# A change to a kernel

A Trainium2 kernel in Tile. Each change is traced through the code before it is run; then its result is given, and at the end why.

## The inputs

From the reference program:

~~~python
D_MODEL = 1024
BATCH = 1
SEQ = 2048
DEPTH = 1
N_ATTN_HEADS = 8
HEAD_DIM = 64
ATTN_WIDTH = N_ATTN_HEADS * HEAD_DIM
DILATED_PATTERNS = ((128, 1), (512, 4), (2048, 16))
SPAN = 128
MAX_DILATION = 16
PAD_MULT = MAX_DILATION * SPAN
LRU_WIDTH = D_MODEL // 2
N_LRU_BLOCKS = 8
LRU_BLOCK = LRU_WIDTH // N_LRU_BLOCKS
CONV_WIDTH = 4
LRU_C = 8.0
MIX_WIDTH = ATTN_WIDTH + LRU_WIDTH
IN_WIDTH = 3 * ATTN_WIDTH + 2 * LRU_WIDTH
D_FF = 4 * D_MODEL
NORM_EPS = 1e-6
kernel_name = "hybrid_dilated_attn_rglru_block"
_drawn_inputs = setup_inputs
def setup_inputs(seed: int = 0) -> dict:
    key = jax.random.key(seed)
    ks = jax.random.split(key, 20)
    f32 = jnp.float32
    def gain(k):
        return 1.0 + 0.05 * jax.random.normal(k, (DEPTH, D_MODEL), f32)
    u = jax.random.uniform(ks[10], (DEPTH, LRU_WIDTH), f32, 0.9, 0.999)
    a0 = u ** (1.0 / LRU_C)
    lru_lambda = jnp.log(a0) - jnp.log1p(-a0)
    return {
        "x": jax.random.normal(ks[0], (BATCH, SEQ, D_MODEL), f32),
        "mix_norm_pre": gain(ks[1]),
        "mix_norm_post": gain(ks[2]),
        "mlp_norm_pre": gain(ks[3]),
        "mlp_norm_post": gain(ks[4]),
        "w_in": jax.random.normal(ks[5], (DEPTH, D_MODEL, IN_WIDTH), f32) * D_MODEL ** -0.5,
        "conv_w": jax.random.normal(ks[6], (DEPTH, CONV_WIDTH, LRU_WIDTH), f32) * CONV_WIDTH ** -0.5,
        "conv_b": 0.01 * jax.random.normal(ks[7], (DEPTH, LRU_WIDTH), f32),
        "w_rgate": jax.random.normal(ks[8], (DEPTH, N_LRU_BLOCKS, LRU_BLOCK, LRU_BLOCK), f32) * LRU_BLOCK ** -0.5,
        "b_rgate": 0.01 * jax.random.normal(ks[9], (DEPTH, LRU_WIDTH), f32),
        "w_igate": jax.random.normal(ks[11], (DEPTH, N_LRU_BLOCKS, LRU_BLOCK, LRU_BLOCK), f32) * LRU_BLOCK ** -0.5,
        "b_igate": 0.01 * jax.random.normal(ks[12], (DEPTH, LRU_WIDTH), f32),
        "lru_lambda": lru_lambda,
        "w_out": jax.random.normal(ks[13], (DEPTH, MIX_WIDTH, D_MODEL), f32) * MIX_WIDTH ** -0.5,
        "w_ff_in": jax.random.normal(ks[14], (DEPTH, D_MODEL, D_FF), f32) * D_MODEL ** -0.5,
        "w_ff_out": jax.random.normal(ks[15], (DEPTH, D_FF, D_MODEL), f32) * D_FF ** -0.5,
    }
def setup_inputs(seed=0):
    import zlib
    import numpy as np
    out = dict(_drawn_inputs(seed))
    spreads = {}
    factors = {'b_rgate': 30.511, 'b_igate': 23.993}
    for name, (base, spread) in spreads.items():
        noise = np.random.default_rng([zlib.crc32(name.encode()), seed]).standard_normal(out[name].shape)
        drawn = base * np.exp(spread * noise) if base else spread * noise
        out[name] = __import__('jax').numpy.asarray(drawn.astype(out[name].dtype))
    for name, factor in factors.items():
        out[name] = (out[name] * factor).astype(out[name].dtype)
    return out
~~~

## The kernel

This version passes the check below. Parts that the changes do not touch are left out, as marked.

~~~python
import collections
import contextlib
import numpy as np
import concourse.bass as bass
import concourse.tile as tile
from concourse import mybir
F32 = mybir.dt.float32
F32R = mybir.dt.float32r
AF = mybir.ActivationFunctionType
ALU = mybir.AluOpType
PSUM = bass.MemoryType.PSUM
DRAM = bass.MemoryType.DRAM
P = 128
S = 2048
D = 1024
KT = D // P
TB = 512
NTB = S // TB
HD = 64
NP = 4
NQ = S // P
DFF = 4096
HT = 1024
FT = DFF // P
FC = 2
NC = 4
MR = P // NC
NBH = HT // TB
NQH = HT // P
SQ2PI = 0.7978845608028654
EPS = 1e-6
NEG = -1.0e30
def f32(ap):
    return ap.bitcast(F32)
def by_residue(ap):
    return ap.rearrange("p (c m) -> p c m", c=NC)
def in_time(ap):
    return ap.rearrange("p (m c) -> p c m", c=NC)
def split(nc, hi, lo, src, lo_eng=None):
    return (nc.scalar.copy(out=hi, in_=src),
            (lo_eng or nc.vector).tensor_tensor(out=lo, in0=src, in1=f32(hi), op=ALU.subtract))
def rsqrt_mean(nc, pool, ss, k, name, eps, e=None):
    v = e or nc.vector
    ms = pool.tile([P, k], F32, tag="rs_ms", bufs=2, name=f"ms_{name}")
    sd = pool.tile([P, k], F32, tag="rs_sd", bufs=2, name=f"sd_{name}")
    r0 = pool.tile([P, k], F32, tag="rs_r0", bufs=2, name=f"r0_{name}")
    t = pool.tile([P, k], F32, tag="rs_t", bufs=2, name=f"t_{name}")
    r = pool.tile([P, k], F32, tag="rs_r", bufs=4, name=f"r_{name}")
# ... lines 49 to 62 left out
def sumsq(nc, p, acc, src, name):
    junk = p.tile([P, src.shape[-1]], mybir.dt.bfloat16, tag="junk", bufs=1, name=f"junk_{name}")
    nc.scalar.activation(out=junk, in_=src, func=AF.Square, accum_out=acc)
class Project:
    def __init__(self, tc, p, pa, pl, bank, cst, scr, x, xT, g1, w_in):
        self.tc, self.nc, self.p, self.pa, self.bank, self.cst, self.scr = tc, tc.nc, p, pa, bank, cst, scr
        self.x, self.xT, self.w_in, self.pl, self.norm, self.ahead = x, xT, w_in, pl, {}, {}
        self.h, self.bc, self.lo = [None] * NBH, [None] * NBH, tc.nc.gpsimd
        self.g1 = p.tile([P, KT], F32, tag="g1", name="g1_sb")
        self.g1_d = g1
    def load_ahead(self, hf, ct):
        self.ahead[hf, ct] = self.load_w(hf, ct)
    def load_w(self, hf, ct, lo_eng=None, px=None):
        if (hf, ct) in self.ahead:
            return self.ahead.pop((hf, ct))
        nc, p = self.nc, px or self.p
        hi = p.tile([P, KT, P], F32R, tag="wH", bufs=4 if px else 2, name=f"wH{hf}_{ct}")
        lo = p.tile([P, KT, P], F32R, tag="wL", bufs=4 if px else 2, name=f"wL{hf}_{ct}")
        for half in range(2):
            k0 = half * (KT // 2)
            raw = (px or self.pa).tile([P, KT // 2, P], F32, tag="wraw", bufs=6 if px else 2, name=f"wraw{hf}_{ct}_{half}")
            nc.sync.dma_start(out=raw, in_=self.w_in[ct, :, k0:k0 + KT // 2, :])
            split(nc, hi[:, k0:k0 + KT // 2, :], lo[:, k0:k0 + KT // 2, :], raw, lo_eng=lo_eng or self.lo)
        return hi, lo
    def load_start(self, ct, px):
        nc, p = self.nc, px
        hi = p.tile([P, KT, P], F32R, tag="wH", bufs=4, name=f"wH0_{ct}")
        lo = p.tile([P, KT, P], F32R, tag="wL", bufs=4, name=f"wL0_{ct}")
        raws = [p.tile([P, KT // 2, P], F32, tag="wraw", bufs=6, name=f"wraw0_{ct}_{i}") for i in range(2)]
        jobs = list(START)
        def weights(k):
            while jobs and jobs[0][0] <= k:
                _, k0, k1 = jobs.pop(0)
                raw = raws[k0 // (KT // 2)][:, k0 % (KT // 2):k0 % (KT // 2) + k1 - k0, :]
                nc.sync.dma_start(out=raw, in_=self.w_in[ct, :, k0:k1, :])
                split(nc, hi[:, k0:k1, :], lo[:, k0:k1, :], raw)
        self.load_x(0, px, weights)
        return hi, lo
    def load_norm(self, tb, px=None):
# ... lines 102 to 105 left out
        ss = p.tile([P, 2, n], F32, tag="ss", bufs=2, name=f"ss{tb}")
        for j in range(n):
            for i in range(parts):
                if px:
                    t = px.tile([P, D], F32, tag="xn", bufs=4, name=f"xn{tb}_{j}")
                else:
                    t = self.pa.tile([P, TB], F32, tag="t512", bufs=3, name=f"xn{tb}_{j}_{i}")
# ... lines 113 to 117 left out
    def load_x(self, tb, px=None, also=None):
        nc, p = self.nc, self.p
        cs = slice(tb * TB, (tb + 1) * TB)
        row = []
        b = tb % NBH
        for k in range(KT):
            if k < KT - SH:
                raw = p.tile([P, TB], F32, tag=f"hL{b}_{k + SH}", bufs=1, name=f"xr{tb}_{k}")
            elif px and not b:
                raw = p.tile([P, TB], F32, tag=f"hL1_{k + SH - KT}", bufs=1, name=f"xr{tb}_{k}")
            elif px:
                raw = px.tile([P, TB], F32, tag="xl", bufs=2, name=f"xr{tb}_{k}")
            else:
                raw = self.pa.tile([P, TB], F32, tag="wraw", bufs=2, name=f"xr{tb}_{k}")
            nc.sync.dma_start(out=raw, in_=self.xT[k, :, cs])
            if tb == 0 and k == 0:
                nc.sync.dma_start(out=self.g1, in_=self.g1_d)
            hi = p.tile([P, TB], F32R, tag="hH", bufs=2 * KT, name=f"hH{tb}_{k}")
            lo = p.tile([P, TB], F32R, tag=f"hL{b}_{k}", bufs=1, name=f"hL{tb}_{k}")
            nc.scalar.activation(out=hi, in_=raw, func=AF.Identity, scale=self.g1[:, k:k + 1])
            nc.vector.scalar_tensor_tensor(out=lo, in0=raw, scalar=self.g1[:, k:k + 1], in1=f32(hi),
                                           op0=ALU.mult, op1=ALU.subtract)
            row.append((hi, lo))
            if also:
                also(k)
        self.h[tb % NBH] = row
    def spread_norm(self, tb):
        nc, p, r = self.nc, self.p, self.norm[tb]
        pbc = self.bank("X", f"pbc{tb}")
        for j in range(TB // P):
            dg = self.pa.tile([P, P], F32, tag="dg", bufs=2, name=f"dg{tb}_{j}")
            nc.vector.tensor_scalar(out=dg, in0=self.cst["ident"], scalar1=r[:, j:j + 1], scalar2=None, op0=ALU.mult)
            nc.tensor.matmul(pbc[:, j * P:(j + 1) * P], self.cst["ones"], dg, start=True, stop=True)
        bcast = p.tile([P, TB], F32, tag="bc", bufs=2, name=f"bc{tb}")
        nc.scalar.copy(out=bcast, in_=pbc)
        self.bc[tb % NBH] = bcast
    def product(self, hf, ct, w, b, tag="P"):
        hi, lo = w
        pe = self.nc.tensor
        z = self.bank(tag, f"z{hf}_{ct}_{b}")
        for k in range(KT):
            hh, hl = self.h[b][k]
            pe.matmul(z, hi[:, k, :], hh, start=(k == 0), stop=False)
            pe.matmul(z, hi[:, k, :], hl, start=False, stop=False)
            pe.matmul(z, lo[:, k, :], hh, start=False, stop=(k == KT - 1))
        return z
    def qkv(self, hf, pr):
        nc, p, scr = self.nc, self.p, self.scr
# ... lines 166 to 173 left out
        for kind, b in steps:
# ... lines 175 to 180 left out
                zn = self.pa.tile([P, TB], F32, tag="t512", bufs=3, name=f"zn{hf}_{ct}_{b}")
# ... lines 182 to 186 left out
                if kind < 2:
                    zh = self.pa.tile([P, TB], F32R, tag="zh", bufs=1, name=f"zh{hf}_{ct}_{b}")
                    zl = self.pa.tile([P, TB], F32R, tag="zl", bufs=1, name=f"zl{hf}_{ct}_{b}")
# ... lines 190 to 194 left out
                else:
# ... lines 196 to 199 left out
                    vs = self.pa.tile([P, TB // P, 2, 2, HD], F32R, tag="vst", bufs=1, name=f"vs{hf}_{ct}_{b}")
# ... lines 201 to 203 left out
    def recurrent_consts(self, conv_w, conv_b, w_r, b_r, w_i, b_i, lam):
        nc, p = self.nc, self.pl
        v, s, g = nc.vector, nc.scalar, nc.gpsimd
        self.cw = p.tile([P, 4, 4], F32, tag="cw", name="cw")
        nc.gpsimd.dma_start(out=self.cw, in_=conv_w)
        vec = self.vec = {}
        for nm, a in (("cb", conv_b), ("br", b_r), ("bi", b_i), ("lam", lam)):
            vec[nm] = p.tile([P, 4], F32, tag=f"vec_{nm}", name=f"vec_{nm}")
            nc.gpsimd.dma_start(out=vec[nm], in_=a)
        self.bd = {}
        for nm, a in (("r", w_r), ("i", w_i)):
            t = self.bd[nm] = p.tile([P, 4, P], F32, tag=f"bd_{nm}", name=f"bd_{nm}")
# ... lines 216 to 218 left out
        nl, ab, e, q, q2, hs = [p.tile([P, 4], F32, tag=f"sp{i}", name=f"sp{i}") for i in range(6)]
# ... lines 220 to 232 left out
        self.ncs = p.tile([P, 4], F32, tag="ncs", name="ncs")
        self.pcs = p.tile([P, 4], F32, tag="pcs", name="pcs")
# ... lines 235 to 238 left out
        self.tail = p.tile([P, 4, 3], F32, tag="tail", name="tail")
        v.memset(self.tail, 0.0)
        self.state = p.tile([P, 4], F32, tag="state", name="state")
        v.memset(self.state, 0.0)
    def recurrent(self, hf, cs, w=None, px=None):
        w = w or {k + c: self.load_w(hf, k + c, px=px) for c in cs for k in (12, 16)}
        for b in range(NBH):
            for c in cs:
                self.recurrent_block(hf, c, b, w[12 + c], w[16 + c], px)
    def recurrent_block(self, hf, c, b, wx, wg, px):
# ... lines 249 to 253 left out
        xr = p.tile([P, TB + 3], F32, tag="xr", bufs=1, name=f"xr{n}")
# ... lines 255 to 257 left out
        xc = p.tile([P, TB], F32, tag="xc", bufs=2 if p is self.pl else 1, name=f"xc{n}")
# ... lines 259 to 267 left out
        r = p.tile([P, TB], F32, tag="lr", bufs=1, name=f"r{n}")
        s.activation(out=r, in_=pr, func=AF.Tanh, scale=0.5, bias=vec["br"][:, c:c + 1])
        i = p.tile([P, TB], F32, tag="li", bufs=1, name=f"i{n}")
        s.activation(out=i, in_=pi, func=AF.Tanh, scale=0.5, bias=vec["bi"][:, c:c + 1])
        th = p.tile([P, TB], F32, tag="lt", bufs=1, name=f"th{n}")
        s.activation(out=th, in_=r, func=AF.Tanh, scale=self.pcs[:, c:c + 1], bias=self.pcs[:, c:c + 1])
        s.activation(out=r, in_=r, func=AF.Exp, scale=self.ncs[:, c:c + 1], bias=self.ncs[:, c:c + 1])
        a2 = p.tile([P, TB], F32, tag="la", bufs=1, name=f"a2{n}")
# ... lines 276 to 283 left out
        gr = p.tile([P, TB], F32, tag="gr", bufs=1, name=f"gr{n}")
        v.tensor_tensor(out=gr, in0=zg, in1=self.bc[b], op=ALU.mult)
        ge = p.tile([P, TB], F32, tag="ge", bufs=1, name=f"ge{n}")
# ... lines 287 to 294 left out
def scr_cols(t, b):
    return t[:, b * TB:(b + 1) * TB]
def twice(t):
    row, *rest = [list(x) for x in t.ap]
    return bass.AP(t.tensor, t.offset, [row, [0, 2], *rest])
def first_loads(nc, sh, scr):
    qs = sh.px.tile([P, HT], F32R, tag="w", bufs=WB, name="qs1_0")
    nc.sync.dma_start(out=f32(qs), in_=f32(scr["q"][1][0][0].rearrange("a c t -> c a t")))
    kh = sh.px.tile([P, 2 * HT], F32R, tag="r", bufs=RB, name="kh1_0")
    for x in range(2):
        nc.sync.dma_start(out=f32(kh[:, x * HT:(x + 1) * HT]), in_=f32(twice(scr["k"][x][0][0, 0])))
    return qs, kh
def attention(tc, p, bank, cst, scr, hf, mask_a_d, mask_b_d, pj, pw=None, px=None, first=None):
# ... lines 308 to 310 left out
    NK = (hf + 1) * HT
    NX = 2 * (hf + 1)
    mask_a = p.tile([P, 2 * P], F32, tag="mask_a", name=f"mask_a{hf}")
    nc.sync.dma_start(out=mask_a, in_=mask_a_d)
    mask_b = p.tile([P, NX * P], F32, tag="mask_b", name=f"mask_b{hf}")
    nc.sync.dma_start(out=mask_b, in_=mask_b_d[:, (4 - NX) * P:])
    def runs(t):
        return t.rearrange("p (i c n m) -> p i n c m", c=NC, n=4, m=MR)
    def transpose_split(blocks, dst_h, dst_l, name):
        t = bank("pT", f"pT{hf}_{name}")
        for i, blk in enumerate(blocks):
            pe.transpose(t[:, i * P:(i + 1) * P], blk, ident)
        split(nc, dst_h, dst_l, t[:, 0:len(blocks) * P])
    def across(t, i):
        a = t[:, (i - 1) * TB + 3 * MR:(i + 1) * TB]
        return bass.AP(a.tensor, a.offset, [list(a.ap[0]), [3 * P + MR, 2], [P, NC], [1, MR]])
    def probs(part, n):
        tags, bufs, n = (("thA", "tlA"), 1, n) if part == "A" else (("thB", "tlB"), 2, n)
        return [p.tile([P, (8 if hf else n) * P], F32R, tag=t, bufs=bufs, name=f"{t}{hf}") for t in tags]
    def fold(dst, o, pat, **kw):
        t = p.tile([HD, TB], F32, tag="fold", bufs=1, name="fold")
        s.copy(out=t, in_=o[HD:P, :])
        v.tensor_tensor(out=dst, in0=o[0:HD, :].rearrange(pat, **kw), in1=t.rearrange(pat, **kw), op=ALU.add)
# ... lines 334 to 338 left out
        def exps(parts=list(parts), cols=list(cols)):
            for j, (c0, w) in enumerate(parts):
                s.activation(out=sm[:, c0:c0 + w], in_=sm[:, c0:c0 + w], func=AF.Exp, scale=-1.0,
                             bias=st[:, 0, u, cols[j]:cols[j] + 1],
                             accum_out=st[:, 1, u, cols[j]:cols[j] + 1])
# ... lines 344 to 346 left out
    def head_loads(pr, u):
# ... lines 348 to 352 left out
        else:
            qs = pw.tile([P, HT], F32R, tag="w", bufs=WB, name=f"qs{n_}") if hf else p.tile([P, HT], F32R, tag="qs", bufs=2, name=f"qs{n_}")
        if given:
            kl = px.tile([P, NK], F32R, tag="r", bufs=RB, name=f"kl{n_}")
        elif px:
            kh, kl = [px.tile([P, NK], F32R, tag="r", bufs=4, name=f"k{x}{n_}") for x in "hl"]
        else:
            kh, kl = [p.tile([P, NK], F32R, tag=f"k{x}", bufs=2, name=f"k{x}{n_}") for x in "hl"]
        vb = p.tile([P, NX * NC, P], F32R, tag="vb", bufs=1 + hf, name=f"vb{n_}")
        qa = (pw or p).tile([P, HT], F32R, tag="w" if hf else "qa", bufs=WB if hf else 1, name=f"qa{n_}")
# ... lines 363 to 365 left out
        def by_runs():
            for i in range(NBH):
                v.tensor_copy(out=qa[:, i * TB:(i + 1) * TB].rearrange("p (n c m) -> p n c m", c=NC, m=MR), in_=runs(qs)[:, i])
# ... lines 369 to 385 left out
    def pair_loads(pr):
        n_ = f"{hf}_{pr}"
        st = {k: pj.tile([P, 2, 2, NQH], F32, tag=f"st{k}", bufs=2, name=f"st{k}{n_}") for k in "AB"}
        na = pj.tile([P, HT], F32, tag="na", bufs=1 + hf, name=f"na{n_}")
        nb = pj.tile([P, HT], F32, tag="nb", bufs=1 + hf, name=f"nb{n_}")
        return st, na, nb
    def values_a(pr):
        n_ = f"{hf}_{pr}"
        va = p.tile([P, NQH + hf, 2 * P], F32R, tag="va", bufs=1, name=f"va{n_}")
# ... lines 395 to 404 left out
    def units(pr):
        env = {}
        def pair_env():
            if not env:
                env["st"], env["na"], env["nb"] = pair_loads(pr)
                if not hf:
                    env["va"] = values_a(pr)
        def head(u):
            def get(rest=True):
                pair_env()
                if u not in env:
                    env["l", u] = head_loads(pr, u)
                    env[u] = next(env["l", u])
                for _ in env["l", u]:
                    if not rest:
                        break
                else:
                    if "va" not in env:
                        env["va"] = values_a(pr)
                return env[u]
            return get
        def part_a(u, b):
# ... lines 427 to 430 left out
            def scores(b2):
# ... lines 432 to 435 left out
                sm = p.tile([P, TB], F32, tag="sm", bufs=SMB[hf], name=f"sm{n_}_{n0}")
# ... lines 437 to 455 left out
            def turn(b2):
                if "p" not in loc:
                    loc["p"] = probs("A", 8)
                th, tl = loc["p"]
                sm, s0 = loc[b2]
                ts = slice(4 * b2 * P + s0, 4 * (b2 + 1) * P)
                transpose_split([sm[:, i:i + P] for i in range(s0, TB, P)], th[:, ts], tl[:, ts], f"{n_}_{b}_{b2}")
# ... lines 463 to 476 left out
        held = {}
        def part_b(u, c):
# ... lines 479 to 487 left out
            def scores(i):
# ... lines 489 to 491 left out
                if i == 0 or hf:
                    loc["s"] = (bank("S", f"SB{n_}_{c}_{i}"),
                                p.tile([P, TB], F32, tag="sm", bufs=SMB[hf], name=f"smB{n_}_{c}_{i}"))
# ... lines 495 to 506 left out
            def turn(k):
                if "p" not in loc:
                    loc["p"] = probs("B", 7 if hf else 3)
                th, tl = loc["p"]
                ts = slice(first[k], first[k] + len(groups[k]) * P)
                transpose_split([sms[i][0][:, sms[i][1] + x * P:sms[i][1] + (x + 1) * P] for x, i in groups[k]],
                                th[:, ts], tl[:, ts], f"B{n_}_{c}_{k}")
            def values():
# ... lines 515 to 528 left out
                if c % 2:
                    dst = env["nb"].rearrange("p (i c m) -> p c i m", c=NC, m=P)[row, c - 1:c + 1]
                    fold(dst, o, "p (c i m) -> p c i m", c=2, m=P)
            return [lambda i=i: scores(i) for i in range(2)], [lambda k=k: turn(k) for k in range(len(groups))], values
        todo = []
        for u in range(2):
            todo += [part_a(u, b) for b in range(NBH)] + [part_b(u, c) for c in range(NC)]
        def ending():
            return join(pr, env["st"], env["na"], env["nb"])
        return todo, ending, [head(u) for u in range(2)]
    def join(pr, st, na, nb):
        R = 2 * NQH
        dma = (g if hf else nc.sync).dma_start
        sas = [pj.tile([P, 4, 4, NC], F32, tag="sa", bufs=2, name=f"sa{hf}_{pr}_{k}") for k in range(2)]
# ... lines 543 to 548 left out
        for k, sa in enumerate(sas):
            for n in range(4):
                pe.matmul(pst[0:R, k * P + n * MR:k * P + (n + 1) * MR], sa[:, n].rearrange("p a c -> p (a c)"), cst["sel"][:, NC:],
                          start=True, stop=True)
            pe.transpose(pst[0:R, (2 + k) * P:(3 + k) * P], st["B"][:, k].rearrange("p u n -> p (u n)"), ident)
        yield
        mA, dA, mB, dB = [pst[0:R, i * P:(i + 1) * P] for i in range(4)]
        jt = pj.tile([P, TB], F32, tag="jt", bufs=1, name=f"jt{hf}_{pr}")
# ... lines 557 to 573 left out
        def weights(b):
            cc = (pw or p).tile([P, 2, TB], F32, tag="w" if hf else "co", bufs=WB if hf else 1, name=f"co{hf}_{pr}_{b}")
            for i in range(2):
                for u in range(2):
                    dma(out=cc[u * HD:(u + 1) * HD, i],
                        in_=scr["co"][hf][pr][i, u:u + 1, b * TB:(b + 1) * TB].partition_broadcast(HD))
            ccs.append(cc)
        amid = hf and pr < NP - 1
        e = v if hf else g
        for b in range(NBH):
            cs = slice(b * TB, (b + 1) * TB)
            if len(ccs) == b:
                yield
                weights(b)
                if hf and not amid:
                    weights(1)
                    yield True
                for _ in range(5 if amid else 0):
                    yield
# ... lines 593 to 601 left out
    def pair(pr):
        todo, ending, _ = units(pr)
        for scores, turn, values in todo:
            if len(turn) == 2:
                for f, t in zip(scores, turn):
                    f()
# ... lines 608 to 612 left out
        for _ in ending():
            pass
    return units if hf else pair
SMB = (3, 4)
WB = 5
RB = 4
GB = 6
SB = 4
BANKS = {"P": 2, "X": 1, "B": 2, "T": 2, "O": 1}
RINGS = {"A": "PPX", "C": "TTO"}
class Shared:
    def __init__(self, pg, bank):
        self.pg, self.bank = pg, bank
    def r(self, name, shape=(P, 4, TB)):
        return self.px.tile(list(shape), F32, tag="r", bufs=RB, name=name)
    def w(self, name, shape=(P, D)):
        return self.px.tile(list(shape), F32, tag="w", bufs=WB, name=name)
    def pair(self, name, shape):
        return [self.pg.tile(list(shape), F32R, tag=f"f{x}", bufs=GB, name=f"{name}{x}") for x in "HL"]
    def s(self, name, shape, dt=F32):
        return self.pg.tile(list(shape), dt, tag="s", bufs=SB, name=name)
def split_there(nc, hi, lo, lo_eng=None):
    split(nc, hi, lo, f32(lo), lo_eng)
def load_w_out(tc, p, w_out, hf, order, cst, between):
    nc = tc.nc
    wo = {}
    for k in reversed(order):
        wo[k] = [p.tile([P, D], F32R, tag=f"wo{x}{k}", name=f"wo{x}{hf}_{k}") for x in "HL"]
# ... lines 641 to 650 left out
class Norm:
    def __init__(self, nc, p, name, bufs=4):
        self.nc, self.st = nc, p.tile([P, 7], F32, tag="nm", bufs=bufs, name=f"nm_{name}")
        self.first, self.second = self.st[:, 0:1], self.st[:, 1:2]
    def half(self):
        e, st = self.nc.vector, self.st
        e.tensor_scalar(out=st[:, 2:3], in0=self.first, scalar1=1.0 / D, scalar2=EPS, op0=ALU.mult, op1=ALU.add)
        e.tensor_scalar(out=st[:, 3:4], in0=st[:, 2:3], scalar1=-0.5, scalar2=None, op0=ALU.mult)
    def full(self):
        v, st = self.nc.vector, self.st
        ss, c, h, r = self.second, st[:, 4:5], st[:, 5:6], st[:, 6:7]
        self.root = self.nc.scalar.activation(out=c, in_=ss, func=AF.Sqrt, scale=1.0 / D, bias=st[:, 2:3])
        v.tensor_scalar(out=h, in0=ss, scalar1=-0.5 / D, scalar2=st[:, 3:4], op0=ALU.mult, op1=ALU.add)
        v.reciprocal(out=c, in_=c)
        v.scalar_tensor_tensor(out=h, in0=c, scalar=h, in1=c, op0=ALU.mult, op1=ALU.mult)
        v.scalar_tensor_tensor(out=r, in0=h, scalar=1.5, in1=c, op0=ALU.add, op1=ALU.mult)
        return r
def mix_columns(nc, sh, scr, hf, order, t):
    mx = {}
    for g0 in range(0, KT, 4):
        n = f"{hf}_{t}_{g0}"
        hi, lo = sh.pair(f"m{n}", (P, 4, P))
        k0 = order[g0]
        sh.mixed = nc.sync.dma_start(out=f32(lo), in_=scr["mix"][hf][k0:k0 + 4, :, t * P:(t + 1) * P].rearrange("k p t -> p k t"))
        split_there(nc, hi, lo, nc.vector if hf and t == 0 else nc.gpsimd)
        for i, k in enumerate(order[g0:g0 + 4]):
            mx[k] = (hi[:, i, :], lo[:, i, :])
    return mx
class OutProj:
    def __init__(self, tc, sh, p, scr, hf, wo, order, x, g2, g3, late=None):
        self.nc, self.sh, self.p, self.scr, self.hf, self.wo, self.order, self.x = tc.nc, sh, p, scr, hf, wo, order, x
        self.tc, self.late = tc, late
        self.ahead = self.load(0)
        self.gb = []
        for n, src in (("2", g2), ("3", g3)):
            self.gb.append([sh.s(f"g{n}b{hf}_{i}", (P, TB)) for i in range(2)])
            for i, t in enumerate(self.gb[-1]):
                with tc.issue_after(late.ins) if late else contextlib.nullcontext():
                    self.nc.sync.dma_start(out=t, in_=src[:, i * TB:(i + 1) * TB].partition_broadcast(P))
    def product(self, t, i, mx):
        pe, order = self.nc.tensor, self.order
        o = self.sh.bank("AC"[i], f"m{self.hf}_{t}_{i}")
        ds = slice(i * TB, (i + 1) * TB)
        for k in order:
            (mh, ml), (wh, wl) = mx[k], self.wo[k]
            pe.matmul(o, mh, wh[:, ds], start=(k == order[0]), stop=False)
            pe.matmul(o, mh, wl[:, ds], start=False, stop=False)
            pe.matmul(o, ml, wh[:, ds], start=False, stop=(k == order[-1]))
        return o
    def load(self, t):
        tt = self.hf * NQH + t
        xt = self.sh.w(f"xt{tt}")
        with self.tc.issue_after(self.late.ins) if self.late else contextlib.nullcontext():
            self.nc.sync.dma_start(out=xt, in_=self.x[tt * P:(tt + 1) * P, :])
        return xt
    def finish(self, t, m):
        nc, sh = self.nc, self.sh
# ... lines 708 to 733 left out
LEFT = {1: "A11", 2: "A12", 3: "S4", 4: "A22", 5: "S1", 6: "S2", 7: "S3"}
RIGHT = {1: "B11", 2: "B21", 3: "B22", 4: "T4", 5: "T1", 6: "T2", 7: "T3"}
def sums_left(e, a11, a12, a21, a22, s1, s2, s3, s4):
    e(s1, a21, a22, ALU.add)
    e(s2, s1, a11, ALU.subtract)
    e(s3, a11, a21, ALU.subtract)
    e(s4, a12, s2, ALU.subtract)
def sums_right(e, b11, b12, b21, b22):
    e(b11, b12, b11, ALU.subtract)
    e(b12, b22, b12, ALU.subtract)
    e(b22, b22, b11, ALU.subtract)
    e(b21, b21, b22, ALU.subtract)
class Factors:
    EARLY, LATE = ("B11", "B21", "T3"), ("T2", "T4", "T1", "B22")
    def __init__(self, nc, sh, hf, pH):
        self.nc, self.sh, self.hf, self.H = nc, sh, hf, {}
        R = {k: sh.r(f"h2r{hf}_{k}", (P, KH, TB)) for k in ("12", "21", "11", "22")}
        self.R = [[R["11"], R["12"]], [R["21"], R["22"]]]
        self.tiles(pH, self.EARLY)
    def tiles(self, pH, names):
        for b in names:
            self.H[b] = [pH.tile([P, KH, TB], F32R, tag=f"h{x}{b}", name=f"h{x}{b}_{self.hf}") for x in "HL"]
    def split(self, b, src, cs, e=None):
        return split(self.nc, self.H[b][0][:, :, cs], self.H[b][1][:, :, cs], src[:, :, cs], lo_eng=e)
    def columns(self, ident, t, h2):
        nc, R = self.nc, self.R
# ... lines 760 to 773 left out
        if th == 0:
            self.split("B11", b11, cs)
            self.split("B21", b21, cs)
        else:
            self.done = self.split("T3", t3, cs)
            if c < 2:
                self.sums(g, cs)
    def sums(self, e, cs):
        (b11, t3), (b21, _) = self.R
        e.tensor_tensor(out=b11[:, :, cs], in0=t3[:, :, cs], in1=b11[:, :, cs], op=ALU.add)
        e.tensor_tensor(out=b21[:, :, cs], in0=b21[:, :, cs], in1=b11[:, :, cs], op=ALU.subtract)
    def late(self, b):
        (t2, _), (t4, b22) = self.R
        v = self.nc.vector
        for c in range(TB // P):
            cs = slice(c * P, (c + 1) * P)
            if b == "T2" and c > 1:
                self.sums(v, cs)
            if b == "T1":
                v.tensor_tensor(out=t2[:, :, cs], in0=b22[:, :, cs], in1=t2[:, :, cs], op=ALU.subtract)
            made = self.split(b, {"T2": t2, "T4": t4, "T1": t2, "B22": b22}[b], cs)
        return made
SCR = {m: i for i, m in enumerate((1, 2, 4, 5, 6, 7, 3))}
SCR_B = {5: 0, 7: 1, 4: 2, 6: 3}
AHEAD = {0: (1, 2, 7, 6, 5, 3, 4), 1: (1, 2, 7, 6, 5, 3, 4), 2: (1, 2)}
def early_factors(nc, sh, scr, w1, j):
    v, g = nc.vector, nc.gpsimd
    raw = [sh.s(f"er{j}_{i}", (P, KH, P)) for i in range(4)]
    a11, a12, a21, a22 = raw
    for i, t in enumerate(raw):
        nc.sync.dma_start(out=t, in_=w1[2 * j + i // 2][:, (i % 2) * KH:(i % 2 + 1) * KH])
    yield
    f = {}
    def made(m, src=None):
        if src is None:
            split_there(nc, *f[m])
        else:
            f[m] = sh.pair(f"e{j}_{m}", (P, KH, P))
            split(nc, *f[m], src)
        for d, t in zip(scr["f"][j, m], f[m]):
            g.dma_start(out=d, in_=f32(t).rearrange("p k t -> p (k t)"))
    def sub(m, x, y, op=ALU.subtract):
        f[m] = sh.pair(f"e{j}_{m}", (P, KH, P))
        v.tensor_tensor(out=f32(f[m][1]), in0=x, in1=y, op=op)
    sub(5, a21, a22, ALU.add)
    sub(7, a11, a21)
    sub(6, f32(f[5][1]), a11)
    v.tensor_tensor(out=a21, in0=a12, in1=f32(f[6][1]), op=ALU.subtract)
    made(7)
    yield
    made(6)
    made(5)
    yield
    for m, t in ((1, a11), (2, a12), (4, a22), (3, a21)):
        made(m, t)
        yield
def mlp_in(tc, sh, scr, hf, H, w1, w2, place):
    nc = tc.nc
    v, s, g, pe = nc.vector, nc.scalar, nc.gpsimd, nc.tensor
    def pair(j):
# ... lines 834 to 836 left out
        def load(f):
            if j < 2:
                return None, None
            t = sh.w(f"w1r{n}_{f}", (P, KT, P))
            nc.sync.dma_start(out=t, in_=w1[2 * j + f])
            return t[:, 0:KH], t[:, KH:KT]
        def factor(m, src):
            f[m] = sh.pair(f"f{n}_{m}", (P, KH, P))
            kept = [(scr["f"][j, m][i], f32(t).rearrange("p k t -> p (k t)")) for i, t in enumerate(f[m])] if m in AHEAD.get(j, ()) else []
            if kept and (hf or j < 2):
                for d, t in kept:
                    nc.sync.dma_start(out=t, in_=d)
                return
            split(nc, *f[m], src)
            for d, t in kept:
                g.dma_start(out=d, in_=t)
        def product(o, m, start):
            hi, lo = f[m]
            bh, bl = H[RIGHT[m]]
            for k in range(KH):
                pe.matmul(o, hi[:, k], bh[:, k], start=start and k == 0, stop=False, skip_group_check=True)
                pe.matmul(o, hi[:, k], bl[:, k], start=False, stop=False, skip_group_check=True)
                pe.matmul(o, lo[:, k], bh[:, k], start=False, stop=k == KH - 1, skip_group_check=True)
        def act(z, src):
            s.activation(out=z, in_=src, func=AF.Relu)
            s.activation(out=z, in_=z, func=AF.Square)
        def add(t, o):
            v.tensor_tensor(out=t, in0=o, in1=t, op=ALU.add)
# ... lines 865 to 867 left out
        a = sh.bank("A", f"za{n}")
        product(a, 1, True)
        yield
        factor(2, a12)
        b = sh.bank("C", f"zb{n}")
        product(b, 2, True)
        a21, a22 = load(1)
        yield
# ... lines 876 to 885 left out
        c = sh.bank("B", f"zc{n}")
        product(c, 7, True)
        yield
        if hf == 0 and j > 1:
# ... lines 890 to 914 left out
        A = place[0] if hf == 0 and j == NJ - 1 else sh.r(f"as{n}")
# ... lines 916 to 918 left out
        sh.stored = g.dma_start(out=scr["a"][hf][j][:, 3:7], in_=A)
# ... lines 920 to 922 left out
    def w2_sums(e, W):
        j = todo.pop(0)
        nc.sync.dma_start(out=W.rearrange("p (f a) d -> p f (a d)", f=2), in_=w2[2 * j:2 * j + 2].rearrange("f p d -> p f d"))
        with tc.issue_after(sh.made.ins):
            sums_right(lambda o, x, y, op: e.tensor_tensor(out=o, in0=x, in1=y, op=op), *[W[:, i] for i in range(4)])
        g.dma_start(out=scr["b"][j], in_=W)
    todo = list(range(NJ))
    return [pair(j) for j in range(NJ)]
def mlp_in_rest(pairs):
    for j in range(0, NJ, 2):
        both = pairs[j:j + 2]
        for i in TURNS[min(j // 2, 2)]:
            next(both[i])
        if j == NJ - 2:
            yield
        for x in both:
            next(x)
TURNS = [(0, 0, 1, 1), (1, 1, 0, 0, 1, 1, 0, 1, 0, 0, 1, 1), (0, 0, 1, 1, 0, 0, 1, 1, 0, 1, 0, 0, 1, 1)]
def mlp_out(tc, sh, p, cst, scr, hf, w2, g4, out, pl):
# ... lines 942 to 949 left out
    def factors(m, j):
        parts = load(m, j)
        for hi, lo in parts:
            split_there(nc, hi, lo)
        return [*parts[0], *parts[1]]
    def load(m, j):
        n = f"{hf}_{m}_{j}"
        i = m_at[m] * NJ + j
        at = (j + 4) % NJ if hf else (i + 3) % 4
        parts = []
        for x, src in (("a", scr["a"][hf][j][:, SCR[m]]),
                       ("b", scr["w2"][j][:, plain[m]] if m in plain else scr["b"][j][:, SCR_B[m]])):
            if not hf and i >= len(order) * NJ - 4:
                if x == "a":
                    t = sh.px.tile([P, 4, TB], F32R, tag="r", bufs=RB, name=f"r{n}")
                hi, lo = [t[:, 2 * (x == "b") + k] for k in range(2)]
            elif not hf and i < 4:
                t = pl.tile([P, D], F32R, tag=f"y{2 * i + (x == 'b')}", name=f"{x}{n}")
# ... lines 968 to 972 left out
            else:
                q = pl if at < EARLY7 else p
                hi, lo = [q.tile([P, TB], F32R, tag="e", bufs=4 * (EARLY7 - 4 if at < EARLY7 else NJ - EARLY7),
# ... lines 976 to 980 left out
    def product(o, t, j, fs, fresh):
        ah, al, bh, bl = fs
        ts = slice(t * P, (t + 1) * P)
        pe.matmul(o, ah[:, ts], bh, start=fresh and j == 0, stop=False, skip_group_check=True)
        pe.matmul(o, ah[:, ts], bl, start=False, stop=False, skip_group_check=True)
        pe.matmul(o, al[:, ts], bh, start=False, stop=j == NJ - 1, skip_group_check=True)
    def take(m, t, o):
        lo, hi = y[t], y[n4 + t]
        dst = {1: lo[:, left], 2: lo[:, left], 6: hi[:, left], 4: hi[:, left], 7: hi[:, right], 5: hi[:, right],
               3: lo[:, right]}[m]
        if m in (2, 4, 5 if hf else 7):
            v.tensor_tensor(out=dst, in0=o, in1=dst, op=ALU.add)
        else:
            s.copy(out=dst, in_=o)
    def gains():
        g4b.append(p.tile([P, D], F32, tag="g4b", name=f"g4b{hf}"))
        with tc.issue_after(cst["load"].ins):
            nc.sync.dma_start(out=g4b[0], in_=g4.partition_broadcast(P))
    def load_x2(tt):
        x2 = sh.w(f"x2e{tt}")
        with tc.issue_after(cst["load"].ins):
            nc.sync.dma_start(out=x2, in_=scr["x2"][tt])
        return x2
    def finish(t):
        tt = hf * NQH + t
        ss, c, h, r = [p.tile([P, 1], F32, tag=f"ss{k}", bufs=2, name=f"ss{k}{tt}") for k in range(4)]
# ... lines 1007 to 1027 left out
    def finish_left(t):
        tt = hf * NQH + t
        st = Norm(nc, p, f"y{tt}")
        x2 = load_x2(tt)
        sumsq(nc, p, st.first, y[t][:, left], f"y{tt}_0")
        st.half()
        g.tensor_tensor(out=y[t][:, left], in0=y[t][:, left], in1=g4b[0][:, left], op=ALU.mult)
        return st, x2
    def finish_right(t, o, st, x2):
        tt = hf * NQH + t
        sumsq(nc, p, st.second, o, f"y{tt}_1")
        v.tensor_tensor(out=y[t][:, right], in0=o, in1=g4b[0][:, right], op=ALU.mult)
        r = st.full()
        for ds in (left, right):
            v.scalar_tensor_tensor(out=y[t][:, ds], in0=y[t][:, ds], scalar=r, in1=x2[:, ds], op0=ALU.mult, op1=ALU.add)
            nc.sync.dma_start(out=out[tt // NC, tt % NC][:, ds], in_=y[t][:, ds])
    g4b, banks = [], {}
    if hf == 0:
        sets = [(m, j) for m in order for j in range(NJ)]
        made, jobs = {}, []
        def part(q):
            if q >= 4 * len(sets):
                return
            hi, lo = made[q // 4][q // 2 % 2]
            k = q % 2
            if k == 0:
                s.copy(out=hi, in_=f32(lo))
            else:
                v.tensor_tensor(out=lo, in0=f32(lo), in1=f32(hi), op=ALU.subtract)
# ... lines 1057 to 1061 left out
        for i, (m, j) in enumerate(sets):
            if j == 0:
                if m in (1, 2, 7):
                    o = [sh.bank(x, f"o{hf}_{m}_{t}") for t, x in enumerate("AOAA")]
                if m == 2:
                    gains()
            for k in {len(sets) - 20: (-2, -1), len(sets) - 14: (-4, -3)}.get(i, ()):
                made[len(sets) + k] = load(*sets[k])
            if 5 <= i < len(sets) - 7:
                made[i + 3] = load(*sets[i + 3])
            (ah, al), (bh, bl) = made[i]
            for t in range(n4):
                product(o[t], t, j, (ah, al, bh, bl), m in (1, 2, 7))
                part(4 * i + t + 4 + LEAD)
                if j == NJ - 1:
                    if not y:
                        y += [pl.tile([P, D], F32, tag=f"y{t}", name=f"y{hf}_{t}") for t in range(NQH)]
                    take(m, t, o[t])
                    if m in (2, 4):
                        jobs.append(finish(t if m == 2 else n4 + t))
                if jobs and t % 2 and next(jobs[0], True):
                    jobs.pop(0)
                yield
        for job in jobs:
            for _ in job:
                pass
        return
    ahead = [factors(order[0], j) for j in range(EARLY7 - 4)]
    yield
    for m, then in zip(order, (*order[1:], None)):
# ... lines 1092 to 1101 left out
        fs = []
        for j in range(NJ):
            f = ahead.pop(0) if ahead else factors(m, j)
            if last and j >= NJ // 2:
                fs.append(f)
                continue
# ... lines 1108 to 1110 left out
        if then:
            ahead = [factors(then, j) for j in range(NJ if then == order[-1] else 3)]
        if not y:
            for i in range(4):
                y2 = sh.r(f"y{hf}_{i}").rearrange("p a d -> p (a d)")
                y += [y2[:, :D], y2[:, D:]]
        for t in range(n4):
            if last:
                for j in range(NJ // 2, NJ):
                    product(o[t], t, j, fs[j - NJ // 2], fresh)
                    yield
                finish_right(t, o[t], *ends[t])
                continue
            take(m, t, o[t])
            if m == 4:
                for _ in finish(n4 + t):
                    pass
def interleave(units, rest):
    ends = []
    def fill(n, then=None):
        for i in range(n):
            next(rest, None)
            if i == 0 and then:
                then()
        if ends and next(ends[0], True):
            ends.pop(0)
    todo, loads = [], []
    for pr in range(NP):
# ... lines 1139 to 1141 left out
        loads += load
    n = len(todo) // len(loads)
    for _ in range(8):
        fill(FIRSTFILL // 8)
        loads[0](False)
    loads.pop(0)
    for f in todo[0][0]:
        fill(2, f())
    for k, (_, turn, values, ending) in enumerate(todo):
        ahead = todo[k + 1][0] if k + 1 < len(todo) else [lambda: None] * 2
        early = k % n < 4 and loads
        if early:
            loads[0](False)
        turn[0]()
        fill(2)
        fill(2, ahead[0]())
        if early:
            loads[0](False)
            if k % n == 3:
                loads.pop(0)
        turn[1]()
        fill(2)
        fill(1 if k + n >= len(todo) else 2 - k % 2, ahead[1]())
        values()
        if ending:
# ... lines 1167 to 1171 left out
FIRSTFILL = 32
LEAD = 4
EARLY7 = 10
NJ = FT // 2
KH = KT // 2
ORDER2 = (1, 6, 5, 3, 2, 7, 4), (1, 2, 6, 7, 5, 4, 3)
START = ((0, 0, 2), (1, 2, 4), (3, 4, 8))
def trunk(tc, x, xT, g1, g2, g3, g4, w_in, conv_w, conv_b, w_r, b_r, w_i, b_i, lam, w_out, w1, w2,
# ... lines 1180 to 1182 left out
    def sb(name, side):
        return tc.tile_pool(name=name, bufs=1, side=side, reuse_waits="tile")
    def pp(name, side):
        return tc.tile_pool(name=name, bufs=1, side=side, space=PSUM, reuse_waits="tile")
    order = [4, 5, 6, 7, 0, 1, 2, 3]
    with (
        tc.tile_pool(name="cst", bufs=1, side="left") as c,
        tc.tile_pool(name="scr", bufs=1, space=DRAM) as d,
    ):
        cst = {}
        cst["ident"] = c.tile([P, P], F32, name="ident")
        nc.gpsimd.dma_start(out=cst["ident"], in_=ident_d)
        cst["sel"] = c.tile([P, NC + MR], F32, name="sel")
        nc.gpsimd.dma_start(out=cst["sel"], in_=sel_d)
        cst["ones"] = c.tile([P, P], F32, name="ones")
        nc.vector.memset(cst["ones"], 1.0)
        cst["eps"] = c.tile([P, 1], F32, name="eps")
        eps = c.tile([P, 1], F32, name="eps0")
        nc.vector.memset(eps, EPS)
        nc.scalar.activation(out=cst["eps"], in_=eps, func=AF.Identity)
        rs2 = c.tile([P, S // P], F32, name="rs2")
        def halves(shape, dt, n, nm):
            return [[d.tile(shape, dt, name=f"s{nm}{hf}_{i}") for i in range(n)] for hf in range(2)]
        scr = {
# ... lines 1207 to 1210 left out
            "mix": [d.tile([KT, P, HT], F32, name=f"smix{hf}") for hf in range(2)],
            "x2": [d.tile([P, D], F32, name=f"sx2{i}") for i in range(S // P)],
            "a": [[d.tile([P, 7, TB], F32, name=f"sa{hf}_{j}") for j in range(NJ)] for hf in range(2)],
            "b": [d.tile([P, 4, TB], F32, name=f"sb{j}") for j in range(NJ)],
            "w2": [d.tile([P, 3, TB], F32, name=f"sw2{j}") for j in range(NJ)],
            "f": {(j, m): d.tile([2, P, TB], F32, name=f"sf{j}_{m}") for j in AHEAD for m in AHEAD[j]},
            "wout": [d.tile([P, D], F32, name=f"swo{k}") for k in range(KT)],
# ... lines 1218 to 1221 left out
        def bank(tag, name):
            if tag in RINGS:
                turn[tag] += 1
                tag = RINGS[tag][turn[tag] % 3 - 1]
            return banks.tile([P, TB], F32, tag=tag, bufs=BANKS[tag], name=name)
        wst = contextlib.ExitStack()
        def load_wo(hf, between=lambda: None):
            return load_w_out(tc, wst.enter_context(sb(f"wo{hf}", "right")), scr["wout"], hf, order, cst, between)
        with contextlib.ExitStack() as st:
# ... lines 1231 to 1236 left out
            with sb("x0", "right") as px:
# ... lines 1238 to 1248 left out
                pj.load_norm(3, px)
            products = [(t[0], *map(int, t[1:])) for t in f"{ORDER} {BETWEEN} {LATER}".split() if t[0] in "qr"]
            copies = [(scr["wout"][k], w_out[k]) for k in order]
            for j in range(NJ):
                copies += [(scr["w2"][j][:, 0], w2[2 * j][:, 0:TB]),
                           (scr["w2"][j][:, 1:3], w2[2 * j + 1].rearrange("p (a d) -> p a d", a=2))]
            def run(steps):
                for kind, *arg in [(t[0], *map(int, t[1:])) for t in steps.split()]:
                    if kind == "q":
                        pj.qkv(*arg)
                    elif kind == "r":
                        pj.recurrent(arg[0], (arg[1],))
                    elif kind == "a":
                        attend(*arg)
                    else:
                        pj.load_x(*arg)
                        pj.spread_norm(*arg)
                    n = 8 if kind == "r" and arg[0] else 1 if len(copies) > 2 * NJ else 0
                    with tc.issue_after(cst["pool"].ins):
                        for dst, src in copies[:n]:
                            nc.gpsimd.dma_start(out=dst, in_=src)
                    del copies[:n]
                    if kind in "qr":
                        products.pop(0)
                        if products:
                            nxt, hf, i = products[0]
                            pj.load_ahead(hf, i if nxt == "q" else 12 + i)
            place = {"S": ("B", "B"), "pT": ("T", "T"), "o": ("O", "T")}
            with sb("at0", "right") as pa:
                attend = attention(tc, pa, lambda k, n: bank(place[k][0], n), cst, scr, 0, mask_a, mask_b, pa)
                run(ORDER)
            pg = per.enter_context(sb("g2", "right"))
            sh = Shared(pg, bank)
            run(BETWEEN)
            lst.close()
            wo = load_wo(0)
            pj.lo = nc.vector
            early = [early_factors(nc, sh, scr, w1, j) for j in range(2)]
            for step in LATER.split():
                run(step)
                for _ in range(5):
                    if early and next(early[0], True):
                        early.pop(0)
            for rest in early:
                for _ in rest:
                    pass
            ready = [mix_columns(nc, sh, scr, 0, order, t) for t in range(2)]
        sh.px = per.enter_context(sb("px", "left"))
        def half(hf, wo, mx):
            with contextlib.ExitStack() as st:
                F = Factors(nc, sh, hf, st.enter_context(sb(f"hA{hf}", "left")))
                h2 = {}
                po = st.enter_context(sb(f"op{hf}", "left"))
                with contextlib.nullcontext():
                    place = [po.tile([P, 4, TB], F32, name=f"place{hf}")]
                    op = OutProj(tc, sh, po, scr, hf, wo, order, x, g2, g3, sh.mixed if hf else None)
                    def columns(t):
                        F.columns(cst["ident"], t, h2.pop(t))
                    for t in range(NQH):
                        m = [op.product(t, 0, mx[t])]
                        if t > 1:
                            columns(t - 2)
                        m.append(op.product(t, 1, mx[t]))
                        h2[t] = op.finish(t, m)
                        if t < NQH - 2:
                            with tc.issue_after(op.squared.ins):
                                mx.append(mix_columns(nc, sh, scr, hf, order, t + 2))
                    wst.close()
                    F.tiles(st.enter_context(sb(f"hB{hf}", "right")), F.LATE)
                    pairs = mlp_in(tc, sh, scr, hf, F.H, w1, w2, place)
                    next(pairs[0])
                    columns(NQH - 2)
                    for j in (0, 1, 1, 2):
                        next(pairs[j])
                    columns(NQH - 1)
                    for j in (2, 0):
                        next(pairs[j])
                    made = F.done
                    for step in (1, "T2", 0, "T4", 1, "T1", 0, 1, "B22"):
                        with tc.issue_after(made[0].ins), tc.issue_after(made[1].ins):
                            if step in F.LATE:
                                made = F.late(step)
                            else:
                                next(pairs[step])
                sh.made = made[1]
                end = mlp_in_rest(pairs)
                next(end)
            return end
        def run_all(steps):
            for _ in steps:
                pass
        with per, tc.manual_schedule(engines={mybir.EngineType.PE}):
            end = half(0, wo, ready)
            with sb("y0", "left") as pl, sb("z0", "left") as p:
                rest = mlp_out(tc, sh, p, cst, scr, 0, w2, g4, out, pl)
                next(rest)
                first = first_loads(nc, sh, scr)
                run_all(end)
                cst["stored"] = sh.stored
                with sb("at1", "right") as pa:
                    with tc.manual_schedule(engines={mybir.EngineType.Activation, mybir.EngineType.DVE, mybir.EngineType.SP}):
                        last = interleave(attention(tc, pa, lambda k, n: bank(place[k][1], n), cst, scr, 1, mask_a, mask_b, p,
                                             sh.px, sh.px, first), rest)
                calls = []
                def between():
                    for _ in range(4):
                        next(rest, None)
                    calls.append(0)
                    if len(calls) == 4:
                        run_all(last)
                wo = load_wo(1, between)
                run_all(rest)
                with tc.issue_after(cst["load"].ins):
                    ready = [mix_columns(nc, sh, scr, 1, order, t) for t in range(2)]
            end = half(1, wo, ready)
            with sb("y1", "left") as pl, sb("z1", "left") as p:
                rest = mlp_out(tc, sh, p, cst, scr, 1, w2, g4, out, pl)
                next(rest)
                run_all(end)
                run_all(rest)
FIRST = 0
SH = 2
ORDER = "q00 r02 q01 a0 r03 q02 a1 q03 x2 x3 a2 q10 a3"
BETWEEN = "r10 r11 r12 r13"
LATER = "q11 q12 q13"
def _by_residue(t):
    return t.reshape(NTB, P, NC, -1).transpose(0, 2, 1, 3).reshape(t.shape)
def _constants():
    run = np.arange(P).reshape(MR, NC).T.reshape(-1)
    dist = run[:, None] + P - np.concatenate([run, run + P])[None, :]
    mask_a = -np.where((dist >= 0) & (dist <= P), 0.0, NEG).astype(np.float32)
    dist = np.arange(P)[:, None] + 3 * P - np.arange(4 * P)[None, :]
    mult = ((dist >= 0) & (dist <= P)) * 1 + ((dist >= 0) & (dist % 4 == 0))
    mask_b = -np.where(mult > 0, np.log(np.maximum(mult, 1)), NEG).astype(np.float32)
    i = np.arange(P)[:, None]
    sel = np.concatenate([i // MR == np.arange(NC), i % MR == np.arange(MR)], axis=1).astype(np.float32)
    return np.eye(P, dtype=np.float32), sel, mask_a, mask_b
# ... lines 1386 to 1403 left out
def kernel(**inputs):
# ... lines 1405 to 1408 left out
    for i, a in enumerate(_layout(inputs)):
        a = np.ascontiguousarray(a)
        arrays[f"in_{i}_dram"] = a
        args.append(nc.dram_tensor(f"in_{i}_dram", a.shape, mybir.dt.from_np(a.dtype), kind="ExternalInput").ap())
    out = nc.dram_tensor("out_0_dram", (1, S, D), F32, kind="ExternalOutput").ap()
    with tile.TileContext(nc, schedule_with_timeline_sim=True) as tc:
        trunk(tc, *args, out)
    r = _run(nc, [arrays], core_ids=[0])
    return r.results[0]["out_0_dram"]
~~~

## The check

Each version is built for the chip and then run in the instruction-level simulator with its race detector on. The run must end, and the outputs must be finite and agree with the reference within bounds. A version can fail by a data race, a semaphore race, a deadlock, NaN or inf, wrong values, a read of memory that it has not written, or a refusal by the build. The simulator fills memory that was never written with NaN and refuses most reads of bytes that still belong to an earlier tile. Tile gives a tile its slot at its first write; tiles of one tag take their slots in the order in which the code first writes them, while other ready work may be reordered; a deadlock over slots is found when the kernel is built. The race detector takes semaphore waits and drains, with what follows from them, as order. Queue order serves between TensorE's matmuls and transposes, except in the row-tile case below; on another engine it does not order a compute instruction's write after an earlier compute instruction's read, whatever the distance. It also counts as data races, when nothing orders them, two engines on one PSUM bank and 32-partition quadrant, reads included; two matmuls from different row tiles of one tiling mode into one bank and quadrant; and two Pool instructions in which different Q7 cores both read or both write the same 16 partitions, the cores being counted from each operand's start partition. A wait on an engine's compute instruction covers its earlier compute instructions. Most reads of SBUF or PSUM bytes last written under another tensor's name are refused, padding included.

## Change 1, to the kernel above

~~~diff
--- before.py
+++ after.py
@@ -1263,7 +1263,7 @@
                     else:
                         pj.load_x(*arg)
                         pj.spread_norm(*arg)
-                    n = 8 if kind == "r" and arg[0] else 1 if len(copies) > 2 * NJ else 0
+                    n = 1 if len(copies) > 2 * NJ else 6 if kind in "qr" and arg[0] else 0
                     with tc.issue_after(cst["pool"].ins):
                         for dst, src in copies[:n]:
                             nc.gpsimd.dma_start(out=dst, in_=src)
@@ -1279,19 +1279,15 @@
                 run(ORDER)
             pg = per.enter_context(sb("g2", "right"))
             sh = Shared(pg, bank)
-            run(BETWEEN)
+            early = [early_factors(nc, sh, scr, w1, j) for j in range(2)]
+            for step in BETWEEN.split():
+                run(step)
+                for _ in early.pop(0) if step in ("q11", "q12") else ():
+                    pass
             lst.close()
             wo = load_wo(0)
             pj.lo = nc.vector
-            early = [early_factors(nc, sh, scr, w1, j) for j in range(2)]
-            for step in LATER.split():
-                run(step)
-                for _ in range(5):
-                    if early and next(early[0], True):
-                        early.pop(0)
-            for rest in early:
-                for _ in rest:
-                    pass
+            run(LATER)
             ready = [mix_columns(nc, sh, scr, 0, order, t) for t in range(2)]
         sh.px = per.enter_context(sb("px", "left"))
         def half(hf, wo, mx):
@@ -1369,8 +1365,8 @@
 FIRST = 0
 SH = 2
 ORDER = "q00 r02 q01 a0 r03 q02 a1 q03 x2 x3 a2 q10 a3"
-BETWEEN = "r10 r11 r12 r13"
-LATER = "q11 q12 q13"
+BETWEEN = "r10 q11 r11 q12 r12 r13"
+LATER = "q13"
 def _by_residue(t):
     return t.reshape(NTB, P, NC, -1).transpose(0, 2, 1, 3).reshape(t.shape)
 def _constants():
~~~

### Trace

1. The diff, in order.
   - Copy count in `run`: changes how many `copies` entries (DRAM to DRAM, Pool queue) follow each step.
   - Main sequence: `early_factors` (tags `s`, `fH`, `fL` of pool `g2`; DRAM `scr["f"]`) moves before `lst.close()` and `load_wo(0)`. Each generator now runs whole, after q11 and after q12.
   - `run(LATER)` replaces the stepped loop.
   - `BETWEEN` and `LATER`: q11 and q12 move between the recurrent steps, so tags `wH`, `wL`, `wraw`, `t512`, `zh`, `zl` and `vst` and the recurrent tags are met in another order. `pj.lo` is still gpsimd for q11 and q12.

2. Copy counts. NJ = FT // 2 = 16, and `copies` holds 8 + 32 = 40 entries. ORDER starts q00 r02 q01 a0 r03 q02 a1 q03. Each of these eight sees a length above 32 and takes one, leaving 32. All eight `wout` copies are out by then, as before. Then x2, x3 and a2 take 0. q10 has kind q and arg[0] = 1, so it takes 6 (26 left). a3 takes 0. BETWEEN follows: r10 leaves 20, q11 leaves 14, r11 leaves 8, q12 leaves 2, r12 takes the last 2, and r13 slices an empty list. All `scr["w2"]` tiles are written before `mlp_out` reads them.

3. Can the new expression fail on a step's arguments? `x2` gives kind x and `a0` gives kind a; `kind in "qr"` is tested before `arg[0]`, and every step carries one digit at least. `cst["pool"]` is set in an unseen line, but the first step already needed it in the old code. The six copies after q10 now enter the Pool queue ahead of a3. They read kernel inputs and write tiles that nothing else touches at that time, so no dependency on a3 arises.

4. Prefetch against order. `products` is built from the same three strings that are run, so the filtered order is q00 r02 q01 r03 q02 q03 q10 r10 q11 r11 q12 r12 r13 q13. After q10, `load_ahead(1, 12)` runs; r10 pops (1, 12) and loads (1, 16). After r10, `load_ahead(1, 1)` serves q11. After q11, `load_ahead(1, 13)` serves r11. After q12, 14; after r12, 15; after r13, `load_ahead(1, 3)` for q13. Every key is popped by the very next product, and none is left over or fetched by a wrong step.

5. Could `wH` with `bufs=2` deadlock under the mix? r10 holds wH1_12 and wH1_16. The tile for q11 is next in tag order and takes the slot of wH1_12, whose readers are the r10 products, which need nothing later. ORDER already alternates q and r in r02 q01 and q01 then r03, with the same tile counts. The inner `steps` of `qkv` are partly left out, but they are unchanged. The release chain runs only backwards in code order.

6. Data state across the mix. `self.h[b]` and `self.bc[b]` for half 1 come from x2 and x3, with b = 0 and 1, and no later `load_x` runs. Recurrent `state` and `tail` are allocated with four columns of c, and `recurrent_block` takes its own c; parts of it are left out. Successive blocks of one c remain in order b = 0, 1. q11 writes q, k and v scratch for pair 1, while the `r` steps go to the mix; neither is read by the other on the printed lines. Half 1's q, k and v are read first in `first_loads` and `attention`, much later.

7. Pool lifetimes. Does anything use `pl` after `lst.close()`? The last `r` step is r13, in BETWEEN, before the close. q13 runs after it, as q11 to q13 did before, so `qkv` needs no tile of the closed pool. q11 and q12 now run while `pl` is still open, which only helps them.

8. `early_factors` slots. `s` has 4 buffers and each generator takes 4 raws of [P,4,128] fp32, 2 KiB each. Generator 1's raws wait for generator 0's readers, all of them traced earlier. Pairs: seven per generator over GB = 6. Pairs 5, 7, 6, 1, 2, 4 fill six slots; 3 reuses the slot of an earlier pair, after that pair's `made` with its two stores. Generator 1 begins on the slot of another of generator 0's pairs, which is stored too. `a21` is overwritten by `a12 - f[6]` after `sub(5)` and `sub(7)` have read it; then `made(3, a21)` reads the new value. `f32(f[6][1])` is read by that op before `made(6)` alters it. This order inside a generator is unchanged, with the yields dropping no statement.

9. Is each generator exhausted, once? The loop line parses as `for _ in (early.pop(0) if step in ("q11", "q12") else ())`. The pop happens at q11 (j = 0) and q12 (j = 1), each drained. Both names are in BETWEEN. `factor` for j < 2 reads `scr["f"][j, m]` for all seven m, which AHEAD[0] and AHEAD[1] both name, so all are written.

10. Space. `g2` was already opened before `lst.close()` and stays open; now its tags are first written while the `lst` pools live. Its tags come to 4 x 2 + 12 x 2 = 32 KiB. Whether the builder fits this beside the `lst` pools depends on pool lines left out; the pool itself coexisted with them before, so the printed lines show no added pool. The total cannot be formed.

11. Engines. The low halves of q11 and q12 weights now go to gpsimd: `tensor_tensor` with `raw` and `f32(hi)`, both SBUF fp32, output SBUF. PSUM is not touched, which is what the Trainium skill's GPSIMD Engine Reference demands. All operands cover 128 partitions from 0, so each Q7 core stays on its own 16. The stores of `scr["f"]` stay on the Pool queue, with Tile's waits from the split.

12. `mix_columns` for `ready` still comes after q13 and takes `fH`/`fL` slots freed by generator 1's stores. It reads `scr["mix"][0]`, complete since half 0. `load_wo(0)` reads `wout`, complete by step 2.

13. Weighing. No ordering, slot or data fault emerges. The riskiest new access is the first write of `g2` tiles while the recurrent pools are open; it is covered by `pg` being entered before `lst.close()` in both versions. A space refusal from unseen pools is the leftover risk, ahead of a slot cycle. The forecast is a pass.

Verdict before the run: it passes the check (chance of passing: 85 in 100).

### Result

The version passed the check. It also gave the right result on a Trainium2 chip.

## Why change 1 passed

A near version deadlocked:

~~~text
DeadlockException: Deadlock detected!
Tile er1_1_5482 (needed by I-5486, InstDMACopy from kernel.py::804) is waiting for a slot of tag 's' of pool 'g2' (bufs=4); all of that tag's slots are held by er0_1_4996, er0_2_4997, er0_3_4998, er1_0_5481.
If the tiles on a line above must be live at the same time, raise bufs= for their tag or give some of them another tag.
  line 1413, in kernel: with tile.TileContext(nc, schedule_with_timeline_sim=True) as tc:
~~~

From that version to this one:

~~~diff
--- before.py
+++ after.py
@@ -1283,13 +1283,10 @@
             for step in BETWEEN.split():
                 run(step)
-                for _ in range(4 if step in ("q11", "q12") else 0):
-                    next(early[step == "q12"], None)
+                for _ in early.pop(0) if step in ("q11", "q12") else ():
+                    pass
             lst.close()
             wo = load_wo(0)
             pj.lo = nc.vector
             run(LATER)
-            for rest in early:
-                for _ in rest:
-                    pass
             ready = [mix_columns(nc, sh, scr, 0, order, t) for t in range(2)]
         sh.px = per.enter_context(sb("px", "left"))
~~~

The tightest place is tag `s` of pool `g2`. It has `SB = 4` buffers, and `early_factors` takes four raws per generator and holds them into its closing loop: a11 is released by `made(1, a11)`, and a12, a22 and a21 by the last three trips of the closing loop. A second generator can therefore get all four of its raws when all four trips of the first stand earlier in the code. `for _ in early.pop(0) if step in ("q11", "q12") else ():` drains generator 0 after q11, so generator 1's raws at q12 wait only for earlier instructions.

The near version called `next` four times at q11. A generator yields after the loads, after `made(7)`, after `made(5)` and after each closing trip, seven yields in all. Four calls stop just after `made(1, a11)`. Only er0_0 is free, er1_0 takes its slot, and er1_1 needs another. The message lists the holders as er0_1, er0_2, er0_3 and er1_0. The remaining readers of er0 were traced only in `for rest in early:` after `run(LATER)`, where they first write pairs of tags `fH` and `fL`, behind generator 1's pairs in those tags' order, and those pairs wait for generator 1's raws.

The deciding rule is the slot order within a tag, stated in the check, here that of `fH` and `fL` while the slots of `s` are all held; the message shows the holders in `s`. The kernel before the change met it too, since it popped a generator only once exhausted.

The trace in hindsight. The forecast was right. Steps 8 and 9 decided it: generator 0's raw readers are "all of them traced earlier", and each generator is "drained" at its pop.

Step 11 is too broad in "The low halves of q11 and q12 weights now go to gpsimd". The `load_ahead(1, 1)` after r13 in the old `BETWEEN` already ran with `pj.lo` as gpsimd, so that tile of q11 did not change. The `load_ahead(1, 3)` for q13 after r13 does newly go to gpsimd.

Steps 6, 7 and 10 rested on left-out lines of `recurrent_block`, `qkv` and the `lst` pools. The pass settles the space doubt and the slot doubt. The chip's right result also stands behind the order of q and r steps.

To carry over. When generators sharing a tag are moved or stepped differently, count the yields against the tag's `bufs` and check that the earlier generator's reader which must free a slot is traced before the later one's write that needs it, or at least does not wait on that write in any way, be it by data, by a tag's order or by a fixed engine order.
